# A change to a kernel

A Trainium2 kernel in raw Bass. Each change is traced through the code before it is run; then its result is given, and at the end why.

## The inputs

From the reference program:

~~~python
D_MODEL = 1024
BATCH = 1
SEQ = 1024
DEPTH = 1
DEC_BATCH = 8
DEC_SEQ = 8
PAST_LEN = 1024
PAGE_SIZE = 128
HEAD_DIM = 64
ATTN_SCALE = HEAD_DIM ** -0.5
BLOCK = 128
A_Q_HEADS = 4
A_KV_HEADS = 2
A_GROUP = A_Q_HEADS // A_KV_HEADS
A_WINDOW = 128
B_HEADS = 6
B_BRANCHES = ((128, 1), (512, 4), (2048, 16))
B_SPAN = 2048
C_WIDTH = 6 * HEAD_DIM
CONV_WIDTH = 3
A_Q_W = A_Q_HEADS * HEAD_DIM
A_KV_W = A_KV_HEADS * HEAD_DIM
B_W = B_HEADS * HEAD_DIM
MIX_WIDTH = A_Q_W + B_W + C_WIDTH
IN_WIDTH = A_Q_W + 2 * A_KV_W + 3 * B_W + 3 * C_WIDTH
N_BUCKETS = 32
MAX_DISTANCE = 2048
N_ATT_HEADS = A_Q_HEADS + B_HEADS
N_GROUPS = 4
EXPERTS_PER_GROUP = 4
N_EXPERTS = N_GROUPS * EXPERTS_PER_GROUP
TOP_K = 2
EXPERT_FF = 512
RMS_EPS = 1e-6
NEG_INF = -1e30
kernel_name = 'hybrid_swa_dilated_shortconv_hmoe_step'
_drawn_inputs = setup_inputs
def setup_inputs(seed: int = 0) -> dict:
    key = jax.random.key(seed)
    ks = jax.random.split(key, 24)
    nrm = jax.random.normal
    La = min(A_WINDOW, PAST_LEN)
    Lb = min(B_SPAN, PAST_LEN)
    return {
        'x_prompt': nrm(ks[0], (BATCH, SEQ, D_MODEL), jnp.float32),
        'x_sample': nrm(ks[1], (DEC_BATCH, DEC_SEQ, D_MODEL), jnp.float32),
        'cache_a_k': nrm(ks[2], (DEPTH, DEC_BATCH, La, A_KV_HEADS, HEAD_DIM), jnp.float32),
        'cache_a_v': nrm(ks[3], (DEPTH, DEC_BATCH, La, A_KV_HEADS, HEAD_DIM), jnp.float32),
        'cache_b_k': nrm(ks[4], (DEPTH, DEC_BATCH, Lb, B_HEADS, HEAD_DIM), jnp.float32),
        'cache_b_v': nrm(ks[5], (DEPTH, DEC_BATCH, Lb, B_HEADS, HEAD_DIM), jnp.float32),
        'state_conv': nrm(ks[6], (DEPTH, DEC_BATCH, CONV_WIDTH - 1, C_WIDTH), jnp.float32),
        'rel_bias_table': 0.5 * nrm(ks[7], (N_BUCKETS, N_ATT_HEADS), jnp.float32),
        'w_in': nrm(ks[8], (DEPTH, D_MODEL, IN_WIDTH), jnp.float32) * D_MODEL ** -0.5,
        'w_out': nrm(ks[9], (DEPTH, MIX_WIDTH, D_MODEL), jnp.float32) * MIX_WIDTH ** -0.5,
        'conv_w': nrm(ks[10], (DEPTH, CONV_WIDTH, C_WIDTH), jnp.float32) * CONV_WIDTH ** -0.5,
        'attn_sinks': nrm(ks[11], (DEPTH, A_Q_HEADS), jnp.float32),
        'norm_mix': 1.0 + 0.05 * nrm(ks[12], (DEPTH, D_MODEL), jnp.float32),
        'norm_ffn': 1.0 + 0.05 * nrm(ks[13], (DEPTH, D_MODEL), jnp.float32),
        'w_group': nrm(ks[14], (DEPTH, D_MODEL, N_GROUPS), jnp.float32) * D_MODEL ** -0.5,
        'b_group': 0.01 * nrm(ks[15], (DEPTH, N_GROUPS), jnp.float32),
        'w_router': nrm(ks[16], (DEPTH, D_MODEL, N_EXPERTS), jnp.float32) * D_MODEL ** -0.5,
        'b_router': 0.01 * nrm(ks[17], (DEPTH, N_EXPERTS), jnp.float32),
        'w_gate': nrm(ks[18], (DEPTH, N_EXPERTS, D_MODEL, EXPERT_FF), jnp.float32) * D_MODEL ** -0.5,
        'w_up': nrm(ks[19], (DEPTH, N_EXPERTS, D_MODEL, EXPERT_FF), jnp.float32) * D_MODEL ** -0.5,
        'w_down': nrm(ks[20], (DEPTH, N_EXPERTS, EXPERT_FF, D_MODEL), jnp.float32) * EXPERT_FF ** -0.5,
        'norm_final': 1.0 + 0.05 * nrm(ks[21], (D_MODEL,), jnp.float32),
    }
def setup_inputs(seed=0):
    import zlib
    import numpy as np
    out = dict(_drawn_inputs(seed))
    spreads = {}
    factors = {'attn_sinks': 8.0, 'b_group': 37.515, 'b_router': 10.596}
    for name, (base, spread) in spreads.items():
        noise = np.random.default_rng([zlib.crc32(name.encode()), seed]).standard_normal(out[name].shape)
        drawn = base * np.exp(spread * noise) if base else spread * noise
        out[name] = __import__('jax').numpy.asarray(drawn.astype(out[name].dtype))
    for name, factor in factors.items():
        out[name] = (out[name] * factor).astype(out[name].dtype)
    return out
~~~

## The kernel

This version passes the check below. Parts that the changes do not touch are left out, as marked.

~~~python
from contextlib import ExitStack
import math
import numpy as np
import concourse.bass as bass
from concourse import mybir
F32 = mybir.dt.float32
F32R = mybir.dt.float32r
I32 = mybir.dt.int32
U32 = mybir.dt.uint32
BF16 = mybir.dt.bfloat16
ALU = mybir.AluOpType
ACT = mybir.ActivationFunctionType
AX = mybir.AxisListType
P = 128
D = 1024
KD = D // P
SEQ = 1024
NB, NT = 8, 8
PAST = 1024
TOK = SEQ + NB * NT
QT_N = SEQ // P
TT = QT_N + 1
DH = 64
A_H, B_H = 4, 6
A_WIN = 128
# ... lines 26 to 30 left out
MASK = -1e30
SCALE = DH ** -0.5
NBUCK = 32
FAR = PAST + NT - 1
GW = FAR + P + 1
GPITCH = GW - 1
XA = SEQ - 2 * P
FARK, NEARK = 256, 512
SK = FARK + NEARK + NT
SKT = (FARK + NEARK) // P
AK = A_WIN + NT
NG, EPG = 4, 4
NE = NG * EPG
FF = 512
FT = FF // P
MAXB = 32
# ... lines 47 to 54 left out
    half = NBUCK // 2
# ... lines 56 to 76 left out
    def step(ins):
        count[0] += 1
        ins.then_inc(sem, 1)
        eng.wait_ge(sem, count[0])
    return step
def project_in(nc, io, keep):
    mixT, KT, V, ident = keep["mixT"], keep["KT"], keep["V"], keep["ident"]
    with ExitStack() as stack:
# ... lines 85 to 98 left out
        HEADS = A_H + B_H
        table = KT_flat[0:NBUCK + 1, HEADS * P:HEADS * P + HEADS]
# ... lines 101 to 109 left out
        bank = [p.ps(f"bank{i}", [P, 512]) for i in range(8)]
# ... lines 111 to 161 left out
        def _(sp):
# ... lines 163 to 169 left out
            def load_w(n):
# ... lines 171 to 180 left out
                if g == "qa":
                    for h in range(A_H):
                        at = P * (h % 2) + DH * (h // 2)
# ... lines 184 to 228 left out
        def _(pool):
# ... lines 230 to 238 left out
        def _(act):
            def root(t):
                n = tokens(t)
                act.wait_ge(squared, t + 1)
                nc.scalar.activation(stats[0:n, t, 1:2], stats[0:n, t, 0:1], ACT.Sqrt, bias=eps[0:n, :],
                                     scale=1.0 / D).then_inc(rooted, 1)
# ... lines 245 to 256 left out
            for t in range(TT):
# ... lines 258 to 261 left out
                nc.scalar.activation(scratch[0:n, :], x_tile[t % 3][0:n, :], ACT.Square,
                                     accum_out=stats[0:n, t, 0:1]).then_inc(squared, 1)
# ... lines 264 to 272 left out
            for n in range(CH * len(GROUPS)):
# ... lines 274 to 276 left out
                for i in act_pieces[g]:
# ... lines 278 to 280 left out
                    if g == "qb" or (g == "qa" and j < 2):
                        tile = 2 + j if g == "qb" else j
                        nc.scalar.activation(mixT[:, tile, c:c + m], src, ACT.Copy, scale=SCALE).then_inc(act_out, 1)
                    elif g == "xc":
                        nc.scalar.activation(XC[:, j, c:c + m], src, ACT.Copy).then_inc(act_out, 1)
                    else:
                        tile = 1 + j if g == "kb" else 0
                        nc.scalar.activation(KT[:, tile, c:c + m], src, ACT.Copy).then_inc(act_out, 1)
# ... lines 289 to 292 left out
            for t in range(TT):
                act.wait_ge(v_made, t + 1)
                nc.scalar.activation(V[0:tokens(t), t, :], bank[6 + t % 2][0:tokens(t), :], ACT.Copy).then_inc(v_copied, 1)
# ... lines 296 to 303 left out
        def _(dve):
            step = stepper(dve, dve_step)
            def x_rest(t):
                n = tokens(t)
                for c in range(2):
                    dve.wait_ge(xT_hi_made, 2 * t + c + 1)
                    cols = (slice(None), slice(4 * c, 4 * c + 4), slice(P * t, P * t + n))
                    nc.vector.tensor_tensor(xT_rest[cols], bank[2 * (t % 2) + c][:, :].rearrange("p (k c) -> p k c", k=4)[:, :, 0:n],
                                            xT_hi[cols].bitcast(F32), ALU.subtract).then_inc(xT_rest_made, 1)
# ... lines 313 to 318 left out
            for t in range(TT):
# ... lines 320 to 322 left out
                nc.vector.scalar_tensor_tensor(out=x_tile[t % 3][0:n, :], in0=x_tile[t % 3][0:n, :],
                                               scalar=stats[0:n, t, 2:3], in1=norm_g[0:n, :],
                                               op0=ALU.mult, op1=ALU.mult).then_inc(normed, 1)
# ... lines 326 to 336 left out
            def begin_u():
                dve.wait_ge(bias_stored, 16 * HEADS)
# ... lines 339 to 352 left out
            for n in range(CH * len(GROUPS)):
# ... lines 354 to 357 left out
                for i in dve_pieces[g]:
# ... lines 359 to 361 left out
                    if g == "qb" or (g == "qa" and j < 2):
                        tile = 2 + j if g == "qb" else j
                        nc.vector.tensor_scalar(mixT[:, tile, c:c + m], src, SCALE, None, ALU.mult).then_inc(dve_out, 1)
# ... lines 365 to 368 left out
                    elif g == "bg":
                        nc.vector.tensor_tensor(mixT[:, 5 + j, c:c + m], src, XC[:, j, c:c + m], ALU.mult).then_inc(dve_out, 1)
                    elif g == "xc":
                        nc.vector.tensor_copy(XC[:, j, c:c + m], src).then_inc(dve_out, 1)
                    else:
                        tile = 1 + j if g == "kb" else 0
                        nc.vector.tensor_copy(KT[:, tile, c:c + m], src).then_inc(dve_out, 1)
                if j == 0:
                    rest_w(n // CH + 1)
                if g == "cg":
# ... lines 379 to 389 left out
                    if j == CH - 1:
                        nc.vector.tensor_copy(conv_last[:, :, 0:2], U[:, :, SEQ:SEQ + 2])
                        nc.vector.tensor_copy(conv_last[:, :, 2:18].rearrange("p c (b s) -> p c b s", b=NB),
                                              U[:, :, 2 + SEQ:].rearrange("p c (b t) -> p c b t", b=NB)[:, :, :, NT:NT + 2]).then_inc(last_picked, 1)
# ... lines 394 to 396 left out
        def _(pe):
# ... lines 398 to 422 left out
            for n in range(CH * len(GROUPS)):
# ... lines 424 to 429 left out
                cols = slice(P * j, P * j + P)
# ... lines 431 to 437 left out
            def turn_k(m):
# ... lines 439 to 441 left out
                for j in range(CH if kind == "b" else 1):
                    tile = 1 + j if kind == "b" else 0
                    ins = nc.tensor.transpose(bank[m % KR][0:tokens(t), P * j:P * j + P], KT[:, tile, P * t:P * t + tokens(t)], ident[:, :])
# ... lines 445 to 447 left out
            for t in range(TT):
                if t >= 2:
                    pe.wait_ge(v_copied, t - 1)
                for k in range(KD):
                    cols = slice(P * t, P * t + tokens(t))
                    for x, (wt, xt) in enumerate(((w_hi, xT_hi), (w_rest, xT_hi), (w_hi, xT_rest))):
                        ins = nc.tensor.matmul(bank[6 + t % 2][0:tokens(t), :], xt[:, k, cols], w_tiles(wt, n)[:, k, :],
                                               start=(k == 0 and x == 0), stop=(k == KD - 1 and x == 2))
                ins.then_inc(v_made, 1)
                if t == 0:
                    last = CH * len(GROUPS) - 1
                    pe.wait_ge(act_out, total(act_pieces, last))
                    pe.wait_ge(dve_out, total(dve_pieces, last))
                    pe.wait_ge(last_picked, 1)
                    for c in range(CH):
                        ins = nc.tensor.transpose(bank[5][0:18, P * c:P * c + P], conv_last[:, c, :], ident[:, :])
                    ins.then_inc(last_turned, 1)
                for m in K_AFTER[t]:
                    turn_k(m)
# ... lines 467 to 475 stand in the diff
        stage = keep["stage"]
        bias_b = stage[:, 0:B_H * SEQ].rearrange("p (h x) -> p h x", h=B_H)
        bias_a = stage[:, B_H * SEQ:B_H * SEQ + A_H * 2 * P].rearrange("p (h x) -> p h x", h=A_H)
        w_out = stage[:, :].rearrange("p (k c) -> p k c", k=KD)
# ... lines 480 to 486 stand in the diff
        recip = p.sb("recip", [P, COLS])
        sinks = p.sb("sinks", [P, A_H])
        sink_col = p.sb("sink_col", [A_H, 1])
        sink_pick = p.sb("sink_pick", [A_H, P])
        sink_rows = p.sb("sink_rows", [P, 1])
        bias_sb = p.sb("bias_sb", [P, SK])
        bias_sa = p.sb("bias_sa", [P, AK])
        k_cache = p.sb("k_cache", [P, 2, SKT, BW])
        V_flat = V[:, :, :].rearrange("p t c -> p (t c)")
        v_cache = [p.sb("v_cache", [P, SKT, BW]), V_flat[:, 0:SKT * BW].rearrange("p (t c) -> p t c", t=SKT)]
        va_cache = V_flat[:, SKT * BW:SKT * BW + NB * P].rearrange("p (b c) -> p b c", b=NB)
        values_s = V_flat[:, SKT * BW + NB * P:SKT * BW + NB * P + BW]
        kT_s = p.sb("kT_s", [P, 2, CH, SK])
        ka_cache = p.sb("ka_cache", [P, NB, P])
        kaT_s = p.sb("kaT_s", [P, NB, AK])
        v_new = p.sb("v_new", [NT, 4, BW])
        va_new = p.sb("va_new", [NT, NB, P])
        q_blk = p.sb("q_blk", [P, NB, CH, DH])
        qa_blk = p.sb("qa_blk", [P, NB, NT * A_H])
        score = [p.ps(f"score{i}", [P, SEQ]) for i in range(2)]
        turn = [p.ps(f"turn{i}", [P, 512]) for i in range(2)]
        value = [p.ps(f"value{i}", [P, 512]) for i in range(2)]
        w_out_loaded = p.sem("w_out_loaded")
        bias_loaded = [p.sem(f"bias_loaded{i}") for i in range(QT_N)]
# ... lines 511 to 520 left out
        new_k = p.sem("new_k")
        scored = p.sem("scored")
        biased = p.sem("biased")
        exped = p.sem("exped")
        act_step = p.sem("act_step2")
        dve_step = p.sem("dve_step2")
        turned = p.sem("turned2")
        act_turned = p.sem("act_turned")
        dve_turned = p.sem("dve_turned")
        valued = p.sem("valued")
        values_taken = p.sem("values_taken")
        scaled = p.sem("scaled")
# ... lines 533 to 552 stand in the diff
            for b in (2 * r, 2 * r + 1):
                for k in range(SKT if r < PAIRS else 0):
                    add("ks", b, k)
        add_keys(0)
        for x in range(2):
            add("aprobs", x)
        for r in range(PAIRS):
            add_keys(r + 1)
            if r:
                add("sout", r - 1)
            add("sprobs", r, 0, 4)
            add("sprobs", r, 4, 3)
        add("sout", PAIRS - 1)
        def wait_taken(eng, upto):
            if upto >= 0:
                eng.wait_ge(act_turned, upto // 2 + 1)
            if upto >= 1:
                eng.wait_ge(dve_turned, (upto + 1) // 2)
        def groups_of(*key):
            return [n for n, g in enumerate(groups) if g[:len(key)] == key]
        def take(eng, n):
            g = groups[n]
            src = turn[n % 2]
            eng.wait_ge(turned, n + 1)
# ... lines 577 to 583 stand in the diff
            elif g[0] == "aprobs":
                eng.wait_ge(valued, DUOS)
                x = g[1]
                eng_copy(eng, n, probsT[:, x, 0, :], src[:, 0:P], False)
                out, src = probsT[0:NT, x, 1, :], src[0:NT, P:2 * P]
            elif g[0] == "ks":
                b, k = g[1:]
                if b >= 2:
                    eng.wait_ge(scored, UNITS + b)
                out, src = kT_s[:, b % 2, :, P * k:P * k + P], src[:, 0:BW].rearrange("p (g c) -> p g c", c=P)
            elif g[0] == "sout":
                r = g[1]
                for h in range(B_H):
                    rows, c = slice(DH * (h % 2), DH * (h % 2) + DH), h // 2
                    out = mixT[rows, 2 + c, SEQ + 2 * NT * r:SEQ + 2 * NT * (r + 1)].rearrange("p (b t) -> p b t", b=2)
                    picked = src[rows, P * c:P * c + P].rearrange("p (b x) -> p b x", b=2)[:, :, 0:NT * B_H]
                    eng_copy(eng, n, out, picked.rearrange("p b (t h) -> p b t h", h=B_H)[:, :, :, h], h == B_H - 1)
                return
            else:
                r, k, c = g[1:]
                eng.wait_ge(valued, DUOS + 1 + (r - 1 if r >= 1 else 0))
                full = min(c, SKT - k)
                if full < c:
                    eng_copy(eng, n, probsT[0:NT, r % 2, SKT, :], src[0:NT, P * full:P * c], False)
                out, src = probsT[:, r % 2, k:k + full, :], src[:, 0:P * full].rearrange("p (k c) -> p k c", c=P)
            eng_copy(eng, n, out, src, True)
# ... lines 610 to 626 left out
        def _(sp):
            for i in range(QT_N):
                lo = SEQ - P * (i + 1)
                sp.dma_start(bias_b[:, :, lo:lo + P], io["bias_skewed"][:, A_H:HEADS, lo:lo + P]).then_inc(bias_loaded[i], 16)
                if i < 2:
                    sp.dma_start(bias_a[:, :, P * (1 - i):P * (2 - i)], io["bias_skewed"][:, 0:A_H, lo:lo + P]).then_inc(bias_loaded[i], 16)
                if i == 0:
                    sp.dma_start(sinks[:, :], io["sinks"].partition_broadcast(P)).then_inc(sinks_loaded, 16)
                    sp.dma_start(sink_col[:, :], io["sinks"].rearrange("(h o) -> h o", o=1)).then_inc(sinks_loaded, 16)
# ... lines 636 to 639 left out
            for t in range(NT):
                sp.dma_start(bias_sb[B_H * t:B_H * t + B_H, 0:FARK],
                             io["bias_row"][A_H:HEADS, NT - 1 - t:NT - 1 - t + SEQ // 2].rearrange("h (a r) -> h a r", r=16)[:, :, 0:NT]).then_inc(sbias_loaded, 16)
                near = NT - 1 - t + SEQ // 2
                sp.dma_start(bias_sb[B_H * t:B_H * t + B_H, FARK:SK],
                             io["bias_row"][A_H:HEADS, near:near + NEARK + NT]).then_inc(sbias_loaded, 16)
                a0 = FAR - A_WIN - t
                sp.dma_start(bias_sa[A_H * t:A_H * t + A_H, :], io["bias_row"][0:A_H, a0:a0 + AK]).then_inc(sbias_loaded, 16)
            sp.wait_ge(sbias_loaded, 16 * 3 * NT)
            sp.dma_start(bias_sb[DH:P, :], bias_sb[0:DH, :]).then_inc(sbias_copied, 16)
            for x in range(1, 4):
                sp.dma_start(bias_sa[32 * x:32 * x + 32, :], bias_sa[0:32, :]).then_inc(sbias_copied, 16)
            def load_k(b):
                if b >= 2:
                    sp.wait_ge(turned, groups_of("ks", b - 2)[-1] + 1)
# ... lines 655 to 657 left out
            def load_v(b):
                if b == 1:
                    sp.wait_ge(valued, DUOS)
                    sp.dma_start(va_cache[:, :, :], io["cache_a_v"]).then_inc(va_loaded, 16)
                if 2 <= b < NB - 2:
                    sp.wait_ge(valued, DUOS + 1 + b // 2)
                if b >= NB - 2:
                    sp.wait_ge(turned, groups_of("ks", b)[-1] + 1)
# ... lines 666 to 676 left out
            sp.wait_ge(biased, UNITS)
            for j in range(2):
                for hh in range(2):
                    r0 = DH * (2 * hh + j)
                    sp.dma_start(w_out[DH * hh:DH * hh + DH, j, :], io["w_out"][r0:r0 + DH, :]).then_inc(w_out_loaded, 16)
# ... lines 682 to 690 left out
        def _(pool):
# ... lines 692 to 698 left out
            for h in range(B_H):
                half, g = DH * (h % 2), h // 2
                nc.gpsimd.tensor_copy(q_blk[half:half + DH, :, g, 0:NT * B_H].rearrange("p b (t h) -> p b t h", h=B_H)[:, :, :, h],
                                      mixT[half:half + DH, 2 + g, SEQ:TOK].rearrange("p (b t) -> p b t", b=NB)).then_inc(q_blocked, 1)
                done += 1
                pool.wait_ge(q_blocked, done)
            for h in range(A_H):
                half = DH * (h // 2)
                nc.gpsimd.tensor_copy(qa_blk[half:half + DH, :, :].rearrange("p b (t h) -> p b t h", h=A_H)[:, :, :, h],
                                      mixT[half:half + DH, h % 2, SEQ:TOK].rearrange("p (b t) -> p b t", b=NB)).then_inc(q_blocked, 1)
                done += 1
                pool.wait_ge(q_blocked, done)
# ... lines 711 to 719 stand in the diff
                    nc.scalar.activation(sink_e[:, col:col + 1], rows_sink, ACT.Exp,
                                         bias=neg_max[:, col:col + 1]).then_inc(act_step, 1)
            def exp_unit(u):
                i, first, k, window, h = unit(u)
# ... lines 724 to 750 stand in the diff
            for r in range(PAIRS):
                take_all(act, 0, "ks", 2 * r + 2)
                act.wait_ge(biased, UNITS + 2 + r + 1)
                if r < 2:
# ... lines 755 to 761 stand in the diff
                act.wait_ge(valued, DUOS + 1 + r + 1)
                if r:
                    act.wait_ge(turned, groups_of("sout", r - 1)[0] + 1)
                nc.scalar.activation(values_s[:, :], value[0][:, 0:BW], ACT.Copy).then_inc(values_taken, 1)
            take_all(act, 0, "sout", PAIRS - 1)
        @block.vector
        def _(dve):
# ... lines 769 to 795 stand in the diff
                if u + 1 < UNITS:
                    bias(u + 1)
                take_all(dve, 1, "probs", u)
                if u + 1 < UNITS:
                    scale(u + 1)
            take_all(dve, 1, "ka")
            dve.wait_ge(sink_spread, 1)
            nc.vector.tensor_copy(sink_rows[:, :], value[1][:, 0:1]).then_inc(sink_ready, 1)
            dve.wait_ge(sbias_copied, 64)
            dve.wait_ge(exped, UNITS)
            dve.wait_ge(scored, UNITS + 1)
            for x in range(2):
                nc.vector.tensor_tensor_reduce(negs[:, x, 0:AK], score[0][:, AK * x:AK * x + AK], bias_sa[:, :], -1.0, 0.0 - MASK,
                                               ALU.add, ALU.min, neg_max[:, UNITS + PAIRS + x:UNITS + PAIRS + x + 1]).then_inc(biased, 1)
            def take_keys(b):
                if b < NB:
                    if b >= 2:
                        dve.wait_ge(scored, UNITS + b)
                    nc.vector.tensor_copy(kT_s[:, b % 2, :, P * SKT:SK], KT[:, 1:4, SEQ + NT * b:SEQ + NT * b + NT]).then_inc(new_k, 1)
                    take_all(dve, 1, "ks", b)
            take_keys(0)
            for x in range(2):
                col = UNITS + PAIRS + x
                dve.wait_ge(exped, UNITS + x + 1)
                dve.wait_ge(act_step, windows_seen + x + 1)
                step(nc.vector.tensor_tensor(denom[:, col:col + 1], denom[:, col:col + 1], sink_e[:, col:col + 1], ALU.add))
                step(nc.vector.reciprocal(recip[:, col:col + 1], denom[:, col:col + 1]))
                nc.vector.tensor_scalar(probs[:, x, 0:AK], probs[:, x, 0:AK], recip[:, col:col + 1], None, ALU.mult).then_inc(scaled, 1)
            take_keys(1)
            take_all(dve, 1, "aprobs")
            for r in range(PAIRS):
                col = UNITS + r
                dve.wait_ge(scored, UNITS + 1 + 2 * r + 2)
                dve.wait_ge(exped, UNITS + 2 + (r - 1 if r >= 2 else 0))
                nc.vector.tensor_tensor_reduce(negs[:, r % 2, 0:SK], score[(r + 1) % 2][:, 0:SK], bias_sb[:, :], -1.0, 0.0 - MASK,
                                               ALU.add, ALU.min, neg_max[:, col:col + 1]).then_inc(biased, 1)
                take_keys(2 * r + 2)
                dve.wait_ge(exped, UNITS + 2 + r + 1)
                step(nc.vector.reciprocal(recip[:, col:col + 1], denom[:, col:col + 1]))
                nc.vector.tensor_scalar(probs[:, r % 2, 0:SK], probs[:, r % 2, 0:SK], recip[:, col:col + 1], None, ALU.mult).then_inc(scaled, 1)
                take_keys(2 * r + 3)
                take_all(dve, 1, "sout", r - 1)
                take_all(dve, 1, "sprobs", r)
            take_all(dve, 1, "sout", PAIRS - 1)
            for hh in range(2):
                rows = slice(DH * hh, DH * hh + DH)
                for j in range(2):
                    nc.vector.tensor_copy(mixT[rows, j, SEQ:TOK].rearrange("p (b t) -> p b t", b=NB),
                                          value[1][rows, 0:NB * 32].rearrange("p (b t h) -> p b t h", b=NB, h=A_H)[:, :, :, 2 * hh + j])
        @block.tensor
        def _(pe):
            def bank_for(n):
                wait_taken(pe, n - 2)
# ... lines 849 to 863 stand in the diff
                for n in groups_of("probs", u):
                    _, _, k, c = groups[n]
                    bank = bank_for(n)
# ... lines 867 to 901 stand in the diff
                for b in range(4):
                    ins = nc.tensor.transpose(bank[:, P * b:P * b + P], ka_cache[:, 4 * x + b, :], ident[:, :])
                ins.then_inc(turned, 1)
            pe.wait_ge(duo_taken, DUOS)
            pe.wait_ge(sinks_loaded, 48)
            nc.tensor.matmul(value[1][:, 0:1], sink_pick[:, :], sink_col[:, :], start=True, stop=True).then_inc(sink_spread, 1)
            wait_taken(pe, groups_of("ka")[-1])
            pe.wait_ge(q_blocked, HEADS)
            pe.wait_ge(new_k, 1)
            pe.wait_ge(biased, UNITS)
            for b in range(NB):
                at = 32 * (b % 4)
                ins = nc.tensor.matmul(score[0][at:at + 32, AK * (b // 4):AK * (b // 4) + AK], qa_blk[:, b, :], kaT_s[:, b, :],
                                       start=True, stop=True)
            ins.then_inc(scored, 1)
            def keys(r):
                if r == PAIRS:
                    return
                buf = score[(r + 1) % 2]
                if r:
                    pe.wait_ge(biased, UNITS + 2 + r - 1)
                for b in (2 * r, 2 * r + 1):
                    pe.wait_ge(k_loaded[b % 2], 48 * (r + 1))
                    for n in groups_of("ks", b):
# ... lines 926 to 929 left out
                wait_taken(pe, groups_of("ks", 2 * r + 1)[-1])
                pe.wait_ge(new_k, 2 + 2 * r + 1)
                for c, m in ((0, 512), (512, SK - 512)):
                    for g in range(CH):
                        for b in (2 * r, 2 * r + 1):
                            at = DH * (b % 2)
# ... lines 936 to 940 left out
            for x, n in enumerate(groups_of("aprobs")):
                pe.wait_ge(scaled, UNITS + x + 1)
                bank = bank_for(n)
                nc.tensor.transpose(bank[:, 0:P], probs[:, x, 0:P], ident[:, :])
                nc.tensor.transpose(bank[0:NT, P:2 * P], probs[:, x, P:AK], ident[:, :]).then_inc(turned, 1)
            wait_taken(pe, groups_of("aprobs")[-1])
            pe.wait_ge(sink_ready, 1)
            pe.wait_ge(va_loaded, 16)
            for b in range(NB):
                out = value[1][:, 32 * b:32 * b + 32]
                cols = slice(32 * (b % 4), 32 * (b % 4) + 32)
                nc.tensor.matmul(out, va_cache[:, b, :], probsT[:, b // 4, 0, cols], start=True, stop=False)
                ins = nc.tensor.matmul(out, va_new[:, b, :], probsT[0:NT, b // 4, 1, cols], start=False, stop=True)
            ins.then_inc(valued, 1)
# ... lines 955 to 961 left out
            for r in range(PAIRS):
# ... lines 963 to 965 left out
                pe.wait_ge(scaled, UNITS + 2 + r + 1)
                for n in groups_of("sprobs", r):
                    bank = bank_for(n)
                    _, _, k, c = groups[n]
# ... lines 970 to 973 left out
                wait_taken(pe, groups_of("sprobs", r)[-1])
                for b in (2 * r, 2 * r + 1):
                    pe.wait_ge(v_place(b)[1], 64 if r == PAIRS - 1 else 64 * (r + 1))
                for x in range(SKT + 1):
                    for b in (2 * r, 2 * r + 1):
                        at = slice(DH * (b % 2), DH * (b % 2) + DH)
# ... lines 980 to 983 left out
                ins.then_inc(valued, 1)
            turn_values(PAIRS - 1)
def mix_out(nc, io, keep):
    mixT, ident = keep["mixT"], keep["ident"]
    ends, slot_ids, slot_w = keep["ends"], keep["slot_ids"], keep["slot_w"]
    moe = keep["moe"]
    with ExitStack() as stack:
# ... lines 991 to 1026 left out
        place = p.sb("place", [P, TT, NE])
# ... lines 1028 to 1078 left out
        def _(sp):
# ... lines 1080 to 1088 left out
            sp.dma_start(io["x1"][TOK:, :].rearrange("p (k f) -> p k f", f=P), zeros[:, :].unsqueeze(1).to_broadcast([P, KD, P])).then_inc(spare_stored, 16)
# ... lines 1090 to 1110 left out
        def _(pool):
# ... lines 1112 to 1131 left out
        def _(act):
# ... lines 1133 to 1166 left out
        def _(dve):
# ... lines 1168 to 1282 left out
            for t in range(0, TT, 3):
                part = [P, 3, 2, P]
# ... lines 1285 to 1298 left out
        def _(pe):
# ... lines 1300 to 1357 left out
class ExpertWeights:
    names = ("gate", "up", "down")
    steps = [(which, c) for which in names for c in range(2)]
    def __init__(self, nc, io, p):
        self.nc, self.io = nc, io
        tiles = {"gate": KD, "up": KD, "down": FT}
        self.shape = {n: [P, tiles[n], KD * FF // tiles[n]] for n in self.names}
        self.half_tiles = {n: tiles[n] // 2 for n in self.names}
        self.raw, self.rest, self.hi = ({n: [None, None] for n in self.names} for _ in range(3))
        self.loaded = {n: [p.sem(f"{n}_loaded{i}") for i in range(2)] for n in self.names}
        self.hi_made, self.rest_made = p.sem("weights_hi"), p.sem("weights_rest")
    def place(self, p, half):
        with ExitStack() as freed:
            q = Pools(self.nc, freed)
            self.raw["gate"][half] = q.sb(f"w_gate{half}", self.shape["gate"])
            if half == 0:
                with ExitStack() as before:
                    self.w_out_hi = Pools(self.nc, before).sb("w_out_hi", [P, KD, D], F32R)
            for n in ("up", "down"):
                self.raw[n][half] = q.sb(f"w_{n}{half}", self.shape[n])
        for n in self.names:
            self.rest[n][half] = p.sb(f"{n}_rest{half}", self.shape[n], F32R)
    def place_hi(self, p, which, half):
        self.hi[which][half] = p.sb(f"{which}_hi{half}", self.shape[which], F32R)
# ... lines 1382 to 1397 left out
def experts(nc, io, keep):
# ... lines 1399 to 1401 left out
    with ExitStack() as stack:
# ... lines 1403 to 1443 left out
        def expert_loops(eng, block_step):
            def one(pair, half, last):
# ... lines 1446 to 1448 left out
                first = eng.value_load(ends[0:1, bass.ds(e, 1)], min_val=0, max_val=MAXB - 1)
                after = eng.value_load(ends[0:1, bass.ds(e + 1, 1)], min_val=1, max_val=MAXB)
# ... lines 1451 to 1463 left out
        def _(sp):
# ... lines 1465 to 1474 left out
        def _(pool):
# ... lines 1476 to 1504 left out
        def _(act):
# ... lines 1506 to 1535 left out
        def _(dve):
# ... lines 1537 to 1541 left out
            def rows_lo(b, c):
                dve.wait_ge(rowsT_hi_made, 2 * b + c + 1)
                hi = rowsT_hi[:, 4 * c:4 * c + 4, :]
# ... lines 1545 to 1575 left out
        def _(pe):
# ... lines 1577 to 1593 left out
            with pe.Fori(0, NE // 2) as pair:
                for half in range(2):
                    first = pe.value_load(ends[0:1, bass.ds(2 * pair + half, 1)], min_val=0, max_val=MAXB - 1)
                    after = pe.value_load(ends[0:1, bass.ds(2 * pair + half + 1, 1)], min_val=1, max_val=MAXB)
# ... lines 1598 to 1600 left out
                    with pe.Fori(first, after) as b:
# ... lines 1602 to 1612 left out
                        for k in range(FT):
                            for j in range(2):
                                cols = slice(512 * j, 512 * j + 512)
# ... lines 1616 to 1623 left out
def finish(nc, io, keep):
    with ExitStack() as stack:
# ... lines 1626 to 1638 left out
        scaled = p.sem("scaledf")
        block = stack.enter_context(nc.Block())
        @block.sync
        def _(sp):
# ... lines 1643 to 1652 left out
        def _(act):
# ... lines 1654 to 1663 left out
        def _(dve):
# ... lines 1665 to 1676 left out
def program(nc, ins, outs, upto=9):
# ... lines 1678 to 1695 left out
    bias = nc.dram_tensor("bias_scratch", (A_H + B_H, P * GW + P), F32, kind="Internal").ap()
# ... lines 1697 to 1732 left out
        keep["mixT"] = p.sb("mixT", [P, 8, TOK])
# ... lines 1734 to 1738 left out
            keep["KT"] = r.sb("KT", [P, 4, TOK])
            keep["V"] = r.sb("V", [P, TT, VW])
# ... lines 1741 to 1752 left out
_OUTS = [("y_prompt", (1, SEQ, D)), ("y_sample", (NB, NT, D)),
# ... lines 1754 to 1762 left out
def kernel(**inputs):
# ... lines 1764 to 1770 left out
    ins = {n: nc.dram_tensor(f"in_{n}", a.shape, _mybir.dt.from_np(a.dtype), kind="ExternalInput").ap()
           for n, a in arrays.items()}
    outs = {n: nc.dram_tensor(f"out_{n}", shape, _mybir.dt.float32, kind="ExternalOutput").ap() for n, shape in _OUTS}
# ... lines 1774 to 1776 left out
~~~

## The check

Each version is built for the chip and then run in the instruction-level simulator with its race detector on. The run must end, and the outputs must be finite and agree with the reference within bounds. A version can fail by a data race, a semaphore race, a deadlock, NaN or inf, wrong values, a read of memory that it has not written, or a refusal by the build. The simulator fills memory that was never written with NaN and refuses most reads of bytes that still belong to an earlier tile. The race detector takes semaphore waits and drains, with what follows from them, as order. Queue order serves between TensorE's matmuls and transposes, except in the row-tile case below; on another engine it does not order a compute instruction's write after an earlier compute instruction's read, whatever the distance. It also counts as data races, when nothing orders them, two engines on one PSUM bank and 32-partition quadrant, reads included; two matmuls from different row tiles of one tiling mode into one bank and quadrant; and two Pool instructions in which different Q7 cores both read or both write the same 16 partitions, the cores being counted from each operand's start partition. A wait on an engine's compute instruction covers its earlier compute instructions. Most reads of SBUF or PSUM bytes last written under another tensor's name are refused, padding included.

## Change 1, to the kernel above

~~~diff
--- before.py
+++ after.py
@@ -467,9 +467,9 @@
 def attend(nc, io, keep):
     mixT, KT, V, ident = keep["mixT"], keep["KT"], keep["V"], keep["ident"]
     HEADS = A_H + B_H
-    A_ORDER = (0, 2, 1, 3)
-    UNITS = QT_N * HEADS
-    DUOS = UNITS // 2
+    PER_TILE = B_H + 1
+    UNITS = QT_N * PER_TILE
+    DUOS = QT_N * HEADS // 2
     PAIRS = NB // 2
     with ExitStack() as stack:
         p = Pools(nc, stack)
@@ -480,7 +480,8 @@
         negs = p.sb("negs", [P, 2, SEQ])
         probs = p.sb("probs", [P, 2, SEQ])
         probsT = p.sb("probsT", [P, 3, KD, P])
-        COLS = UNITS + PAIRS + 2
+        WIN = UNITS + PAIRS + 2
+        COLS = WIN + A_H * QT_N
         neg_max = p.sb("neg_max", [P, COLS])
         denom = p.sb("denom", [P, COLS])
         sink_e = p.sb("sink_e", [P, COLS])
@@ -533,20 +534,53 @@
         duo_taken = p.sem("duo_taken")
         sink_spread = p.sem("sink_spread")
         sink_ready = p.sem("sink_ready")
-        def place(u):
-            return (u + A_H) % HEADS
         def unit(u):
-            i, s = u // HEADS, place(u)
-            if s < A_H:
+            i, s = divmod(u, PER_TILE)
+            if s == B_H:
                 first = max(0, i - 1)
-                return i, first, i + 1 - first, True, A_ORDER[s]
-            return i, 0, i + 1, False, s - A_H
+                return i, first, i + 1 - first, True, None
+            return i, 0, i + 1, False, s
+        def tiles(u):
+            return unit(u)[2] * (A_H if unit(u)[3] else 1)
+        def win_cols(u):
+            at = WIN + A_H * unit(u)[0]
+            return slice(at, at + A_H)
+        def win_score(k, h):
+            at = 512 * (h // 2) + P * k * (h % 2)
+            return slice(at, at + P * k)
+        def last_duo(u):
+            i, s = divmod(u, PER_TILE)
+            return HEADS // 2 * i + (s // 2 if s < B_H else HEADS // 2 - 1)
+        def duo(q):
+            i, d = divmod(q, HEADS // 2)
+            if d < B_H // 2:
+                us = (PER_TILE * i + 2 * d, PER_TILE * i + 2 * d + 1)
+                return i, 0, i + 1, 2 + d, [(u, 0, DH * n, P + DH * (2 * d + n)) for n, u in enumerate(us)]
+            u, j = PER_TILE * i + B_H, d - B_H // 2
+            _, first, k, _, _ = unit(u)
+            return i, first, k, j, [(u, k * (j + 2 * n), DH * n, DH * n) for n in range(2)]
+        before, after, outs = ([[] for _ in range(UNITS + 3)] for _ in range(3))
+        for q in range(DUOS):
+            i, d = divmod(q, HEADS // 2)
+            k = duo(q)[2]
+            mid = (k + 1) // 2
+            at = PER_TILE * i
+            if d < B_H // 2:
+                after[at + 2 * d + 2].append((q, 0, mid))
+                before[at + 2 * d + 3].append((q, mid, k))
+                outs[at + 2 * d + 3].append(q)
+            elif d == B_H // 2:
+                after[at + PER_TILE].append((q, 0, k))
+                outs[at + PER_TILE + 1].append(q)
+            else:
+                before[at + PER_TILE + 1].append((q, 0, k))
+                outs[at + PER_TILE + 1].append(q)
         groups = []
         def add(what, *rest):
             groups.append((what, *rest))
         for u in range(UNITS):
-            for k in range(0, unit(u)[2], 4):
-                add("probs", u, k, min(4, unit(u)[2] - k))
+            for k in range(0, tiles(u), 4):
+                add("probs", u, k, min(4, tiles(u) - k))
         for x in range(2):
             add("ka", x)
         def add_keys(r):
@@ -577,7 +611,7 @@
             if g[0] == "probs":
                 u, k, c = g[1:]
                 if u >= 3:
-                    eng.wait_ge(valued, (u - 1) // 2)
+                    eng.wait_ge(valued, last_duo(u - 3) + 1)
                 out, src = probsT[:, u % 3, k:k + c, :], src[:, 0:P * c].rearrange("p (k c) -> p k c", c=P)
             elif g[0] == "ka":
                 out, src = kaT_s[:, 4 * g[1]:4 * g[1] + 4, 0:P], src[:, :].rearrange("p (b c) -> p b c", c=P)
@@ -711,9 +745,7 @@
             nc.gpsimd.tensor_copy(kaT_s[:, :, P:AK], KT[:, 0, SEQ:TOK].rearrange("p (b t) -> p b t", b=NB)).then_inc(new_k, 1)
         @block.scalar
         def _(act):
-            sinks_added = 0
-            def exp(u, col, n, rows_sink, sink_bias):
-                nonlocal sinks_added
+            def exp(u, col, n, rows_sink):
                 nc.scalar.activation(probs[:, u % 2, 0:n], negs[:, u % 2, 0:n], ACT.Exp, bias=neg_max[:, col:col + 1],
                                      scale=-1.0, accum_out=denom[:, col:col + 1]).then_inc(exped, 1)
                 if rows_sink is not None:
@@ -724,27 +756,36 @@
                 act.wait_ge(biased, u + 1)
                 if u >= 2:
                     act.wait_ge(turned, groups_of("probs", u - 2)[-1] + 1)
-                exp(u, u, P * k, sinks[:, h:h + 1] if window else None, None)
+                if not window:
+                    exp(u, u, P * k, None)
+                    return
+                for h in range(A_H):
+                    col, at = win_cols(u).start + h, slice(P * k * h, P * k * (h + 1))
+                    ins = nc.scalar.activation(probs[:, u % 2, at], negs[:, u % 2, at], ACT.Exp, bias=neg_max[:, col:col + 1],
+                                               scale=-1.0, accum_out=denom[:, col:col + 1])
+                ins.then_inc(exped, 1)
+                nc.scalar.activation(sink_e[:, win_cols(u)], sink_e[:, win_cols(u)], ACT.Exp).then_inc(act_step, 1)
             def duo_out(q):
-                i, _, _, window, h = unit(2 * q)
+                i, _, _, tile, _ = duo(q)
                 act.wait_ge(valued, q + 1)
-                nc.scalar.activation(mixT[:, h % 2 if window else 2 + h // 2, P * i:P * i + P], value[q % 2][:, 0:P],
+                nc.scalar.activation(mixT[:, tile, P * i:P * i + P], value[q % 2][:, 0:P],
                                      ACT.Copy).then_inc(duo_taken, 1)
             act.wait_ge(sinks_loaded, 48)
             exp_unit(0)
             for u in range(UNITS):
-                if u % 2 and u >= 3:
-                    duo_out(u // 2 - 1)
+                for q in outs[u]:
+                    duo_out(q)
                 if u + 1 < UNITS:
                     exp_unit(u + 1)
                 take_all(act, 0, "probs", u)
-            duo_out(DUOS - 1)
+            for q in outs[UNITS] + outs[UNITS + 1]:
+                duo_out(q)
             take_all(act, 0, "ka")
             act.wait_ge(sink_ready, 1)
             act.wait_ge(turned, groups_of("probs", UNITS - 1)[-1] + 1)
             for x in range(2):
                 act.wait_ge(biased, UNITS + x + 1)
-                exp(x, UNITS + PAIRS + x, AK, sink_rows[:, :], None)
+                exp(x, UNITS + PAIRS + x, AK, sink_rows[:, :])
             for b in (0, 1):
                 take_all(act, 0, "ks", b)
             take_all(act, 0, "aprobs")
@@ -755,7 +796,7 @@
                     act.wait_ge(turned, groups_of("aprobs", r)[-1] + 1)
                 else:
                     act.wait_ge(turned, groups_of("sprobs", r - 2)[-1] + 1)
-                exp(r, UNITS + r, SK, None, None)
+                exp(r, UNITS + r, SK, None)
                 take_all(act, 0, "ks", 2 * r + 3)
                 take_all(act, 0, "sout", r - 1)
                 take_all(act, 0, "sprobs", r)
@@ -769,27 +810,39 @@
             step = stepper(dve, dve_step)
             def bias(u):
                 i, first, k, window, h = unit(u)
-                if u % HEADS == 0:
+                if u % PER_TILE == 0:
                     dve.wait_ge(bias_loaded[i], 32 if i < 2 else 16)
                 dve.wait_ge(scored, u + 1)
                 if u >= 2:
                     dve.wait_ge(exped, u - 1)
                 n = P * k
-                table = bias_a[:, h, 2 * P - n:2 * P] if window else bias_b[:, h, SEQ - n:SEQ]
-                nc.vector.tensor_tensor_reduce(negs[:, u % 2, 0:n], score[u % 2][:, 0:n], table, -1.0, 0.0 - MASK,
-                                               ALU.add, ALU.min, neg_max[:, u:u + 1]).then_inc(biased, 1)
+                if not window:
+                    nc.vector.tensor_tensor_reduce(negs[:, u % 2, 0:n], score[u % 2][:, 0:n], bias_b[:, h, SEQ - n:SEQ], -1.0, 0.0 - MASK,
+                                                   ALU.add, ALU.min, neg_max[:, u:u + 1]).then_inc(biased, 1)
+                    return
+                for h in range(A_H):
+                    col = win_cols(u).start + h
+                    ins = nc.vector.tensor_tensor_reduce(negs[:, u % 2, n * h:n * h + n], score[u % 2][:, win_score(k, h)], bias_a[:, h, 2 * P - n:2 * P], -1.0,
+                                                         0.0 - MASK, ALU.add, ALU.min, neg_max[:, col:col + 1])
+                step(ins)
+                nc.vector.tensor_tensor(sink_e[:, win_cols(u)], sinks[:, :], neg_max[:, win_cols(u)], ALU.add).then_inc(biased, 1)
             windows_seen = 0
             def scale(u):
                 nonlocal windows_seen
                 i, first, k, window, h = unit(u)
                 dve.wait_ge(exped, u + 1)
-                if window:
-                    windows_seen += 1
-                    dve.wait_ge(act_step, windows_seen)
-                    step(nc.vector.tensor_tensor(denom[:, u:u + 1], denom[:, u:u + 1], sink_e[:, u:u + 1], ALU.add))
-                step(nc.vector.reciprocal(recip[:, u:u + 1], denom[:, u:u + 1]))
-                nc.vector.tensor_scalar(probs[:, u % 2, 0:P * k], probs[:, u % 2, 0:P * k], recip[:, u:u + 1], None,
-                                        ALU.mult).then_inc(scaled, 1)
+                if not window:
+                    step(nc.vector.reciprocal(recip[:, u:u + 1], denom[:, u:u + 1]))
+                    nc.vector.tensor_scalar(probs[:, u % 2, 0:P * k], probs[:, u % 2, 0:P * k], recip[:, u:u + 1], None,
+                                            ALU.mult).then_inc(scaled, 1)
+                    return
+                windows_seen += 1
+                dve.wait_ge(act_step, windows_seen)
+                cols = win_cols(u)
+                step(nc.vector.tensor_tensor(denom[:, cols], denom[:, cols], sink_e[:, cols], ALU.add))
+                step(nc.vector.reciprocal(recip[:, cols], denom[:, cols]))
+                heads = probs[:, u % 2, 0:P * k * A_H].rearrange("p (h x) -> p h x", h=A_H)
+                nc.vector.tensor_tensor(heads, heads, recip[:, cols].unsqueeze(2).to_broadcast([P, A_H, P * k]), ALU.mult).then_inc(scaled, 1)
             bias(0)
             scale(0)
             for u in range(UNITS):
@@ -849,15 +902,19 @@
                 return turn[n % 2]
             def scores(u):
                 i, first, k, window, h = unit(u)
-                half = DH * (h // 2 if window else h % 2)
-                qt = h % 2 if window else 2 + h // 2
-                kt = 0 if window else 1 + h // 2
                 if u >= 2:
                     pe.wait_ge(biased, u - 1)
-                for c in range(0, k, 4):
-                    m = P * min(4, k - c)
-                    ins = nc.tensor.matmul(score[u % 2][:, P * c:P * c + m], mixT[half:half + DH, qt, P * i:P * i + P],
-                                           KT[half:half + DH, kt, P * (first + c):P * (first + c) + m], start=True, stop=True)
+                if window:
+                    for h in range(A_H):
+                        half = slice(DH * (h // 2), DH * (h // 2) + DH)
+                        ins = nc.tensor.matmul(score[u % 2][:, win_score(k, h)], mixT[half, h % 2, P * i:P * i + P],
+                                               KT[half, 0, P * first:P * (first + k)], start=True, stop=True)
+                else:
+                    half = slice(DH * (h % 2), DH * (h % 2) + DH)
+                    for c in range(0, k, 4):
+                        m = P * min(4, k - c)
+                        ins = nc.tensor.matmul(score[u % 2][:, P * c:P * c + m], mixT[half, 2 + h // 2, P * i:P * i + P],
+                                               KT[half, 1 + h // 2, P * c:P * c + m], start=True, stop=True)
                 ins.then_inc(scored, 1)
             def turn_probs(u):
                 pe.wait_ge(scaled, u + 1)
@@ -867,35 +924,29 @@
                     for x in range(c):
                         ins = nc.tensor.transpose(bank[:, P * x:P * x + P], probs[:, u % 2, P * (k + x):P * (k + x) + P], ident[:, :])
                     ins.then_inc(turned, 1)
-            def values(q, part):
-                i, first, k, window, _ = unit(2 * q)
-                if part == 0:
-                    wait_taken(pe, groups_of("probs", 2 * q + 1)[-1])
+            def values(q, lo, hi):
+                i, first, k, _, heads = duo(q)
+                if lo == 0:
+                    wait_taken(pe, groups_of("probs", heads[1][0])[-1])
                     if q >= 2:
                         pe.wait_ge(duo_taken, q - 1)
-                mid = (k + 1) // 2
-                for x in range(mid * part, k if part else mid):
-                    for u in (2 * q, 2 * q + 1):
-                        h = unit(u)[4]
-                        half = DH * (h // 2 if window else h % 2)
-                        c0 = DH * (h // 2) if window else P + DH * h
-                        ins = nc.tensor.matmul(value[q % 2][half:half + DH, 0:P], V[:, first + x, c0:c0 + DH], probsT[:, u % 3, x, :],
+                for x in range(lo, hi):
+                    for u, at, half, c0 in heads:
+                        ins = nc.tensor.matmul(value[q % 2][half:half + DH, 0:P], V[:, first + x, c0:c0 + DH], probsT[:, u % 3, at + x, :],
                                                start=(x == 0), stop=(x == k - 1))
-                if k == 1 and part == 0:
-                    ins.then_inc(valued, 1)
-                if k > 1 and part == 1:
+                if lo < hi == k:
                     ins.then_inc(valued, 1)
             scores(0)
             for u in range(UNITS):
                 if u + 1 < UNITS:
                     scores(u + 1)
-                if u % 2 and u >= 3:
-                    values(u // 2 - 1, 1)
+                for part in before[u]:
+                    values(*part)
                 turn_probs(u)
-                if u % 2 == 0 and u >= 2:
-                    values(u // 2 - 1, 0)
-            values(DUOS - 1, 0)
-            values(DUOS - 1, 1)
+                for part in after[u]:
+                    values(*part)
+            for part in before[UNITS] + after[UNITS] + before[UNITS + 1]:
+                values(*part)
             pe.wait_ge(a_loaded, 32)
             for x, n in enumerate(groups_of("ka")):
                 bank = bank_for(n)
~~~

### Trace

1. The diff, in order.
- `UNITS` becomes 8·7 = 56; `DUOS` stays 40; `A_ORDER` goes.
- `COLS` becomes 62 + 32 = 94, with window columns from `WIN` = 62, in `neg_max`, `denom`, `sink_e`, `recip`.
- `unit` is rewritten; `tiles`, `win_cols`, `win_score`, `last_duo`, `duo`, and the lists `before`, `after`, `outs` are new; the `probs` groups use `tiles(u)`.
- `take` gets a new `valued` wait on `probsT` slot reuse.
- ACT: four exps per window unit, one sink exp in `sink_e`; `duo_out` follows `outs`.
- DVE: four reduces plus a sink add; `scale` becomes one broadcast multiply.
- PE: `scores`, `values` and the loop around them.

2. Index maps. For tile i, units 7i..7i+5 are B heads and 7i+6 holds four window heads. Duos d = 0..2 pair heads 2d and 2d+1, write tile 2+d, and read V at `P + DH * (2 * d + n)`, which matches the old `P + DH * h`. Duos d = 3, 4 have j = 0, 1 and heads j+2n; half and V column are both 64n, as `h // 2` gave, and the output tile j equals h % 2. Transposed tile k·(j+2n)+x matches `P * k * h` in `probs`. With k = 2 there are 8 tiles, filling `KD` exactly; `negs` and `probs` need 1024 columns, also exact.

3. Score banks. Do different row tiles meet in one bank? Heads 0, 1 contract partitions 0-63 and `win_score` gives columns 0 and 128k, bank 0; heads 2, 3 contract partitions 64-127 at 512 and 512+128k, bank 1. The maximum is 512+256+256 = 1024. The two row tiles never share a bank. Head 1's `start=True` clears bits over head 0's bank, but clears bits and not data, and head 0 is already complete, as the Trainium skill's PSUM page states. B units sit in the alternate buffer, and reuse waits for `biased`.

4. Window bias. Who makes `sinks` visible to DVE? DVE has no `sinks_loaded` wait. At u = 6 it runs `dve.wait_ge(exped, u - 1)`, so exped ≥ 5, and every `exped` increment comes after ACT's `act.wait_ge(sinks_loaded, 48)`. The order follows through ACT. `step(ins)` waits for the fourth reduce, covering all four `neg_max` columns, before the add reads them. The add alone increments `biased`, so `biased` still rises once per unit, and covers the earlier PSUM reads before PE rewrites the score buffer.

5. Signs. `negs` is minus (score plus bias) and `neg_max` its minimum, so sink + neg_max then Exp equals the old `rows_sink` with `bias=neg_max`. `sinks` has head order h, and the columns `win_cols(u).start + h` agree.

6. ACT window. It waits for `biased` u+1, so `sink_e` is written. Four exps write disjoint ranges and denom columns; only the last increments `exped`, covering the rest. The in-place sink exp increments `act_step` once. DVE `scale` waits for `exped` u+1 and `act_step` windows_seen, 1 through 8; afterwards `windows_seen + x + 1` asks 9 and 10, which the two sample sink exps deliver. `act_step` has only ACT as its setter. The activation without a bias has the form of the `ACT.Square` call.

7. DVE scale. The denom add and reciprocal are each waited by `step`. The multiply reads and writes `probs` through the identical view, both inputs from partition 0 in fp32 SBUF, `recip` broadcast to [128, 4, 128k]. `scaled` rises once per unit. The next exp into this slot waits for the transposes of u-2, which follow `scaled`.

8. Value schedule, at = 7i. d=0: after[at+2], before[at+3]; d=1: after[at+4], before[at+5]; d=2: after[at+6], before[at+7]; d=3: after[at+7]; d=4: before[at+8]; the next tile's d=0: after[at+9]. The order is strictly by q, so `valued` q+1 means duo q. At k = 1, mid = 1: (q,0,1) satisfies `lo < hi == k`, (q,1,1) does not and is empty, so one increment. At k = 2 the parts (0,1), (1,2) increment once; at k = 8, (0,4), (4,8) once. Windows pass (0,k), once. The total is 40.

9. Tail. For at = 49 the largest indices are before[57] and outs[57]; lists have 59 entries. PE finishes before[56] (d=2), after[56] (d=3), before[57] (d=4); ACT drains outs[56] and outs[57]. Nothing is skipped or repeated, so `duo_taken` reaches 40 before the sink matmul takes `value[1]`.

10. `probsT` reuse. Unit u takes slot u%3 after `valued` ≥ last_duo(u-3)+1. For u = 9, unit 6 is the window, last duo d = 4, value 5: all four heads are consumed. For u = 8, unit 5 gives duo 2, value 3. The wait is exact.

11. Could these waits cycle? Taking unit u needs duo last_duo(u-3). For B slot s, its last part is before[at+2(s//2)+3], at most before[u]; for the window it is before[u-1]. PE reaches it ahead of turning u. `bank_for` in turn u needs at most unit u-1's group, whose duo belongs to u-4 and is earlier still. values(q,0,..) waits on a take of unit u-1 or u-2. `duo_taken` q-1: d=4 at before[at+8] needs d=2, taken at outs[at+7]; d=3 at after[at+7] needs d=1, outs[at+5]; the next d=0 needs d=3, outs[at+8]. ACT at outs[at+8] waits for before[at+8], which needs scores(at+9), hence biased at+8, i.e. unit at+7, done by DVE in iteration at+6. No cycle appears.

12. First trip. scores(0), scores(1); ACT exp_unit(0); DVE bias(0), scale(0); turn 0; next iteration u = 1 likewise; after[2] values duo 0 once unit 1 is taken; outs[3] drains it. It runs.

13. Output over Q. `duo_out` writes `mixT` tile j at columns P·i, which held window queries. It waits for `valued`, later than the window's score matmuls on PE; both j tiles are read only by that unit. B tiles are likewise consumed.

14. Sample part. UNITS even and DUOS even keep slot parities; `biased`, `exped`, `scaled` and `scored` bases all use `UNITS` and each rises once per unit. SP's `w_out` write over the bias tables waits for `biased` UNITS, after every table read. `bias_a` is loaded by i = 0, 1 and awaited with 32; tile 0 reads columns 128:256, loaded at i = 0. `take_all` is left out; its parity use is generic over `groups`. The four column tiles grow 32 bytes each, 128 in all.

15. Forecast: a pass. The riskiest new access is DVE's read of `sinks`, with no direct wait; `dve.wait_ge(exped, u - 1)` behind ACT's `sinks_loaded` wait closes it. The row-tile placement in `win_score` and the slot wait in `take` also hold. Residual risk lies in left-out lines.

Verdict before the run: it passes the check (chance of passing: 90 in 100).

### Result

The version passed the check.

## Why change 1 passed

A near version failed with a data race:

~~~text
PsumBankConflict: PSUM bank conflict (core 0): PE WRITE(score0) and the earlier PE WRITE(score0) both use PSUM bank 0, partitions 0-31, and nothing orders them: the earlier instruction is PE instruction #1641 and engine PE is only synchronized with PE instructions through #1636. PSUM collision: two Tensor Engine matmuls from different row tiles (stationary operands at SBUF partitions 0 and 64, tiling mode 64x128) write the same PSUM bank quadrant (partitions 0-127 and 0-127) without ordering. The PE array runs different row tiles of one tiling mode concurrently; on trn2 this is NRT error 1004 (PSUM_COLLISION) at 4 or more fp32 columns per matmul and silently wrong sums at 1-2 columns.
[cut]
~~~

From that version to this one (the hunks that bear on the fault; 2 others are left out):

~~~diff
--- before.py
+++ after.py
@@ -468,5 +468,4 @@
     mixT, KT, V, ident = keep["mixT"], keep["KT"], keep["V"], keep["ident"]
     HEADS = A_H + B_H
-    A_ORDER = (0, 2, 1, 3)
     PER_TILE = B_H + 1
     UNITS = QT_N * PER_TILE
@@ -547,4 +546,7 @@
             at = WIN + A_H * unit(u)[0]
             return slice(at, at + A_H)
+        def win_score(k, h):
+            at = 512 * (h // 2) + P * k * (h % 2)
+            return slice(at, at + P * k)
         def last_duo(u):
             i, s = divmod(u, PER_TILE)
@@ -819,11 +821,10 @@
                                                    ALU.add, ALU.min, neg_max[:, u:u + 1]).then_inc(biased, 1)
                     return
-                for j, h in enumerate(A_ORDER):
-                    col, at = win_cols(u).start + j, slice(n * j, n * (j + 1))
-                    ins = nc.vector.tensor_tensor_reduce(negs[:, u % 2, at], score[u % 2][:, at], bias_a[:, h, 2 * P - n:2 * P], -1.0,
+                for h in range(A_H):
+                    col = win_cols(u).start + h
+                    ins = nc.vector.tensor_tensor_reduce(negs[:, u % 2, n * h:n * h + n], score[u % 2][:, win_score(k, h)], bias_a[:, h, 2 * P - n:2 * P], -1.0,
                                                          0.0 - MASK, ALU.add, ALU.min, neg_max[:, col:col + 1])
                 step(ins)
-                nc.vector.tensor_tensor(sink_e[:, win_cols(u)].rearrange("p (b a) -> p b a", b=2), sinks[:, :].rearrange("p (a b) -> p b a", a=2),
-                                        neg_max[:, win_cols(u)].rearrange("p (b a) -> p b a", b=2), ALU.add).then_inc(biased, 1)
+                nc.vector.tensor_tensor(sink_e[:, win_cols(u)], sinks[:, :], neg_max[:, win_cols(u)], ALU.add).then_inc(biased, 1)
             windows_seen = 0
             def scale(u):
@@ -905,7 +906,7 @@
                     pe.wait_ge(biased, u - 1)
                 if window:
-                    for j, h in enumerate(A_ORDER):
+                    for h in range(A_H):
                         half = slice(DH * (h // 2), DH * (h // 2) + DH)
-                        ins = nc.tensor.matmul(score[u % 2][:, P * k * j:P * k * (j + 1)], mixT[half, h % 2, P * i:P * i + P],
+                        ins = nc.tensor.matmul(score[u % 2][:, win_score(k, h)], mixT[half, h % 2, P * i:P * i + P],
                                                KT[half, 0, P * first:P * (first + k)], start=True, stop=True)
                 else:
@@ -945,5 +946,5 @@
                 for part in after[u]:
                     values(*part)
-            for part in after[UNITS] + before[UNITS + 1]:
+            for part in before[UNITS] + after[UNITS] + before[UNITS + 1]:
                 values(*part)
             pe.wait_ge(a_loaded, 32)
~~~

The likeliest break was the packing of four window heads into one score buffer. Heads 0 and 1 contract over partitions 0-63, heads 2 and 3 over 64-127, and nothing on PE separates them. `at = 512 * (h // 2) + P * k * (h % 2)` gives each row tile its own 2 KiB bank: at k = 1 the starts are 0, 128, 512, 640; at k = 2 they are 0, 256, 512, 768.

The near version went through `A_ORDER` (0, 2, 1, 3) and wrote at `P * k * j`. At k = 1 all four heads fell in bank 0; at k = 2 heads 0 and 2 did. That matches the message: PE writes to score0, bank 0, stationary operands at partitions 0 and 64. The pair is likely heads 0 and 2 of unit 6, the first window unit.

The deciding rule, in the message and on the Trainium skill's PSUM page, is that queue order does not protect different row tiles of one tiling mode in one bank and quadrant.

The kernel before the change scored one head per unit, in alternating buffers, each reused after a `biased` wait.

The near version's tail also lacked `before[UNITS]`, which holds the second half of duo 37, so its `valued` would come up one short (not run). The passing version issues it.

On a chip. No chip run of this version is shown, and a pass in the simulator leaves that open.

The trace in hindsight. The forecast was right. Step 3 decided it: it separates the row tiles by bank, with the correct maximum 512+256+256 = 1024. Steps 8 and 9 recount correctly: 40 increments, with `before[56]` carrying duo d = 2 and `before[57]` carrying d = 4. Step 14 rested on the left-out `take_all`. Step 6 leaned on the `ACT.Square` call for the activation without a bias. The pass settles both doubts for the simulator, along with the `sinks` read of step 4. Step 15 ranked that read above the row-tile placement, though the near run broke at the placement.

To carry over. When several matmuls with stationary operands at different start partitions are merged into one PSUM buffer without waits or drains between them, work out each one's bank for every width, and check that no bank and quadrant receives two row tiles of one tiling mode.
